# A change to a kernel

A Trainium2 kernel in raw Bass. Each change is traced through the code before it is run; then its result is given, and at the end why.

## The inputs

From the reference program:

~~~python
D_MODEL = 1024
BATCH = 1
SEQ = 256
DEPTH = 2
N_MIXERS = 2
MLA_HEADS = 8
MLA_Q_RANK = 384
MLA_KV_RANK = 256
MLA_NOPE_DIM = 128
MLA_ROPE_DIM = 64
MLA_V_DIM = 128
ROPE_THETA = 10000.0
MOBA_HEADS = 8
MOBA_HEAD_DIM = D_MODEL // MOBA_HEADS
MOBA_BLOCK = 256
MOBA_TOP_K = 3
REL_BUCKETS = 32
REL_MAX_DISTANCE = 1024
D_FF = 4 * D_MODEL
Q_BLOCK = 128
RMS_EPS = 1e-6
N_MLA_LAYERS = (DEPTH + 1) // 2
N_MOBA_LAYERS = DEPTH // 2
DEPTH_2 = 1
GRID_W = 64
CTX_LEN = 256
EPS = 1e-6
NA_HEADS = 8
HEAD_DIM = 64
NA_WIDTH = NA_HEADS * HEAD_DIM
NA_ROWS = 8
NA_COLS = 16
SSD_HEADS = 8
SSD_HEAD_DIM = 64
SSD_WIDTH = SSD_HEADS * SSD_HEAD_DIM
SSD_GROUPS = 2
SSD_STATE = 128
SSD_CONV = 3
SSD_CHUNK = 128
GN = SSD_GROUPS * SSD_STATE
XBC_WIDTH = SSD_WIDTH + 2 * GN
MIX_WIDTH = NA_WIDTH + SSD_WIDTH
IN_WIDTH = 3 * NA_WIDTH + SSD_WIDTH + XBC_WIDTH + 2 * SSD_HEADS
D_FF_2 = 2816
FFN_CONV = 3
_drawn_inputs = setup_inputs
def setup_inputs(seed=0):
    out = dict(first_inputs(seed))
    for name, value in second_inputs(seed + 1).items():
        if name != "x":
            out[name + "_2"] = value
    return out
def setup_inputs(seed=0):
    import zlib
    import numpy as np
    out = dict(_drawn_inputs(seed))
    spreads = {}
    factors = {'mla_q_a_norm': 5.154,
     'mla_kv_a_norm': 3.461,
     'mla_q_nope_norm': 5.835,
     'mla_q_rope_norm': 8.0,
     'mla_k_nope_norm': 7.248,
     'mla_k_rope_norm': 8.0,
     'moba_q_norm': 8.0,
     'moba_k_norm': 8.0,
     'ctx_2': 5.284,
     'ada_b_2': 4.563,
     'norm1_w_2': 3.671,
     'rpb_2': 8.0,
     'ssd_conv_b_2': 57.518,
     'a_log_2': 3.469,
     'ssd_d_2': 64.0,
     'ssd_norm_w_2': 5.502,
     'norm2_w_2': 3.37,
     'ffn_conv_b_2': 35.345}
    for name, (base, spread) in spreads.items():
        noise = np.random.default_rng([zlib.crc32(name.encode()), seed]).standard_normal(out[name].shape)
        drawn = base * np.exp(spread * noise) if base else spread * noise
        out[name] = __import__('jax').numpy.asarray(drawn.astype(out[name].dtype))
    for name, factor in factors.items():
        out[name] = (out[name] * factor).astype(out[name].dtype)
    return out
~~~

## The kernel

This version passes the check below. Parts that the changes do not touch are left out, as marked.

~~~python
import math
from contextlib import ExitStack
import numpy as np
import concourse.bass as bass
from concourse import mybir
F32 = mybir.dt.float32
F32R = mybir.dt.float32r
I32 = mybir.dt.int32
ALU = mybir.AluOpType
ACT = mybir.ActivationFunctionType
AX = mybir.AxisListType
P = 128
T = 256
D = 1024
KD = D // P
# ... lines 16 to 23 left out
KF2 = FF2 // P
# ... lines 25 to 27 left out
COLS = dict(attn_norm=16, mlp_norm=16, c_norm=5, q_nope=1, k_nope=1, moba_q=1, moba_k=1, norm1=8, norm2=8,
            ada_cols=32, conv_w=24, conv_b=8, fconv_w=3 * KF2, fconv_b=KF2, ssd_norm=4, c=8, c_ctx=8)
ROWS = dict(q_rope=ROPE, k_rope=ROPE, dt_bias=16, a_log=16, ssd_d=8)
CONSTS = dict(ident=128, upto=256, since=256, after=128, before=128, ones=128, causal=384, grid=128, inv_freq=32)
# ... lines 32 to 45 left out
def alternate(steps):
    seq = [(0, 0), (0, 1), (1, 0)]
    for s in range(1, steps):
        seq += [(0, s + 1)] if s + 1 < steps else []
        seq.append((1, s))
    return seq
# ... lines 52 to 58 stand in the diff
    small, at = {}, 0
    for name, n in SMALL:
        small[name] = at
        at += n
    chunk, unit, down = 0, 0, 0
    first_chunk, first_unit, released = {}, {}, []
    for name, n, units, group in GEMMS:
        first_chunk[name], first_unit[name] = chunk, unit
        if name in MLPS:
            for is_down, step in alternate(n // 2):
                if not is_down:
                    released.append(("gemm", unit + up_step(name, step) + 1))
# ... lines 71 to 73 left out
                else:
                    released.append(("small", small[MLPS[name]] + 4))
        else:
            per = units * group // n
            for j in range(n):
                if (j + 1) % group:
                    down += 1
                    released.append(("down", down))
                else:
                    released.append(("gemm", unit + per * (j // group + 1)))
        chunk += n
        unit += units
# ... lines 86 to 91 stand in the diff
        if name == "z":
            first_unit["na_o"], first_unit["y"] = unit, unit + 2
            unit += 6
# ... lines 95 to 101 stand in the diff
HID0 = dict(mlp0=0, mlp1=16, glu=32)
RAW = ("m0", "h1", "m1")
HC_ORDER = (2, 3, 0, 1)
def causal_order():
    seq = [("S", 0), ("S", 1), ("S", 2)]
    for h in range(H):
# ... lines 108 to 140 left out
def program(nc, weights, x_in, ctx_in, cols_in, rows_in, consts_in, pos_col_in, t5_pos_in, t5_cols_in, rpb_in, gates_dram,
            final_dram, t5_dram, out):
    with ExitStack() as stack:
        def sbuf(name, shape, dt=F32):
            return stack.enter_context(nc.sbuf_tensor(name, shape, dt))
        def sem(name):
            return stack.enter_context(nc.semaphore(name))
# ... lines 148 to 153 left out
        gates = sbuf("gates", [P, 2, D])
# ... lines 155 to 158 left out
        stat = sbuf("stat", [P, 384])
# ... lines 160 to 186 left out
        xn = view(work, 4096, 2, D)
        part = view(arena, 4096, 16, 512)
        ident = const("ident")
# ... lines 190 to 226 left out
        final = arena[:, 8192:8192 + D]
        raw_down = view(arena, 4096, 2, D)
# ... lines 229 to 238 left out
        def act_pair(which, k, a, n):
            return tuple(acts[:, which, p, k * T + a:k * T + a + n] for p in range(2))
        x_in_sb = sem("x_loaded")
        ctx_in_sb = sem("ctx_loaded")
        params_in, consts_in_sb = sem("params_loaded"), sem("consts_loaded")
        zeros_ready = sem("zero_rows_ready")
        rpb_loaded = sem("rpb_loaded")
        w_loaded = [sem(f"w_loaded{i}") for i in range(2)]
        hi_ready, lo_ready = sem("w_hi_ready"), sem("w_lo_ready")
# ... lines 248 to 253 stand in the diff
        t5_pos_sb, t5_inds, t5_evicted = sem("t5_params_loaded"), sem("t5_indicators"), sem("t5_evicted")
        t5_stored = [sem(f"t5_rows_stored{i}") for i in range(2)]
        t5_bias_in = sem("t5_bias_loaded")
        gemm_free = [sem(f"gemm_free{i}") for i in range(4)]
        small_ready = sem("small_ready")
        small_free = [sem(f"small_free{i}") for i in range(4)]
# ... lines 260 to 262 left out
        x_added, x_sq = sem("gated_product_added"), sem("x_squares_summed")
# ... lines 264 to 270 left out
        means_ready, roots_ready = sem("means_ready"), sem("roots_ready")
# ... lines 272 to 277 left out
        out_ready, stored = sem("out_ready"), sem("stored")
        def gbank(u):
            return ps[u % 4]
        def sbank(u):
            return ps[4 + u % 4]
        def gemm_out(eng, u, i=None):
            eng.wait_ge(gemm_ready, u + 1 if i is None else 4 * i + (u + 1))
        def gemm_gone(eng, u):
            eng.wait_ge(gemm_free[u % 4], u // 4 + 1)
        def small_out(eng, u):
            eng.wait_ge(small_ready, u + 1)
        def small_gone(eng, u):
            eng.wait_ge(small_free[u % 4], u // 4 + 1)
# ... lines 291 to 293 left out
            def step(self, ins):
                ins.then_inc(self.sem, 1)
                self.n += 1
            def settle(self):
                self.eng.wait_ge(self.sem, self.n + self.turn)
# ... lines 299 to 309 left out
        def released(eng, c, i=None, per=0):
            kind, value = RELEASED[c]
            semaphore = {"gemm": gemm_ready, "down": down_used, "small": small_ready}[kind]
            eng.wait_ge(semaphore, value if i is None else per * i + value)
# ... lines 314 to 325 left out
        def value_of(name, n, a=0, m=2):
            at = (0 if name == "hx" else 2048) + 512 * n + T * a
            return att[:, at:at + T * m]
# ... lines 329 to 332 left out
        def _(sp):
            sp.dma_start(x[:, :, :], x_in).then_inc(x_in_sb, 16)
            def load(name, j, i=None, pitch=0):
                c = GC[name] + j
                w, at = weights[name], j
                if c >= 2:
                    sp.wait_ge(lo_ready, c - 1 if i is None else pitch * i + (c - 1))
                src = w[at] if i is None else w[pitch * i + at]
                sp.dma_start(raw[:, c % 2, 0:w.shape[2]], src).then_inc(w_loaded[c % 2], 16)
# ... lines 342 to 356 left out
            sp.dma_start(gates[:, :, :].rearrange("p a b -> p (a b)"), gates_dram).then_inc(gates_in, 16)
# ... lines 358 to 362 left out
            sp.wait_ge(gemm_ready, GU["mlp1"])
            sp.dma_start(ctx, ctx_in).then_inc(ctx_in_sb, 16)
            load_mlp("mlp1", 3, 3)
            sp.wait_ge(ada_used, 24)
            sp.dma_start(bias[:, :], rpb_in).then_inc(rpb_loaded, 16)
# ... lines 368 to 375 left out
            sp.wait_ge(gemm_ready, GU["out"])
            sp.dma_start(final, final_dram).then_inc(final_in, 16)
            def load_down(step, i=None):
                if i is not None or step >= 2:
                    sp.wait_ge(down_lo, step - 1 if i is None else 4 * i + (step - 1))
                w = weights["glu_down"]
                sp.dma_start(raw_down[:, step % 2, :], w[step] if i is None else w[4 * i + step])\
                    .then_inc(down_loaded[step % 2], 16)
            sp.wait_ge(normed, 5)
# ... lines 385 to 388 left out
            with sp.Fori(0, 4) as i:
                for step in range(2, 6):
                    load_down(step, i)
                    load("glu", step + 2, i, 4)
            load_down(18)
            load("glu", 20)
            load_down(19)
            load("glu", 21)
# ... lines 397 to 403 stand in the diff
        def _(pool):
            pool.memset(half[:, :], -0.5).then_inc(pool_step, 1)
            pool.wait_ge(pool_step, 1)
            def roots(first, last):
                for n in range(first, last):
                    a, b = ROOTS[n]
                    pool.wait_ge(means_ready, n + 1)
                    pool.tensor_tensor(stat[:, a:b], stat[:, a:b], half[:, 0:b - a], ALU.pow).then_inc(roots_ready, 1)
# ... lines 412 to 414 left out
            roots(0, 5)
# ... lines 416 to 418 left out
            roots(5, 6)
            for n in range(8):
# ... lines 421 to 426 left out
                for m, (dst, a, b) in enumerate(sums):
                    if m > 1:
                        pool.wait_ge(pool_step, CTX0 + 7 * (n // 2) + 3 * (n % 2) + m)
                    pool.tensor_tensor(dst, a, b, ALU.add).then_inc(pool_step, 1)
# ... lines 431 to 433 left out
            roots(6, 8)
            pool.wait_ge(small_ready, SU["att1"] + 24)
            for j in (12, 13):
                ada_load(j, bias)
            roots(8, 10)
# ... lines 439 to 441 left out
            roots(10, 11)
# ... lines 443 to 446 left out
            small_out(pool, SU["cb"] + 1)
            pool.memset(nqT[1][0:64], 0.0).then_inc(zeros_ready, 1)
            pool.wait_ge(zeros_ready, 3)
            roots(11, len(ROOTS))
        @block.tensor
        def _(pe):
            def small_start(u):
                if u >= 4:
                    pe.wait_ge(small_free[u % 4], u // 4)
            def gemm_start(u, i=None):
                if u >= 4:
                    pe.wait_ge(gemm_free[u % 4], u // 4 if i is None else i + u // 4)
            def weights_in(c, i=None, pitch=0):
                pe.wait_ge(lo_ready, c + 1 if i is None else pitch * i + (c + 1))
# ... lines 461 to 466 left out
            def flip(u, pieces, large=False):
                (gemm_start if large else small_start)(u)
                for at, src in pieces:
                    k, m = src.shape[0], src.shape[1]
                    ins = pe.transpose((gbank if large else sbank)(u)[0:m, at:at + k], src, ident[0:k, 0:k])
                ins.then_inc(gemm_ready if large else small_ready, 1)
            def rows_to_cols(name):
                for t in range(2):
                    pe.wait_ge(normed, t + 1)
# ... lines 476 to 487 stand in the diff
                flip(SU[name] + n, [(P * f, x[:, t, (4 * half + f) * P:(4 * half + f + 1) * P]) for f in range(4)])
            def rows_units(c, u, kts, width, piece, lhs, group=1, i=None, pitch=0, between=None):
                pieces = range(0, width, piece)
                for g in range(group):
                    weights_in(c + g, i, pitch)
                    w = slot(c + g, kts, width)
                    for m, a in enumerate(pieces):
                        for t in range(len(lhs)):
# ... lines 496 to 498 left out
                            for k in range(kts):
                                ins = product(gbank(n)[:, 0:piece], lhs[t](kts * g + k),
# ... lines 501 to 519 left out
            def rows_of(which, kts=0):
                return [lambda k, t=t: act_pair(which, kts + k, t * P, P) for t in range(2)]
            def cols_unit(c, u, feats, which, i=None, pitch=0, start_=True):
                w = slot(c, KD, 256)
                gemm_start(u, i)
                for n, (f, wh) in enumerate(zip(feats, which)):
# ... lines 526 to 539 left out
            def mlp(name, norm, steps, tiles, turns, after=None, then=None):
                c0, u0, d0 = GC[name], GU[name], SU[MLPS[name]]
# ... lines 542 to 548 left out
                def down(n, s, i=None):
                    weights_in(c0 + n, i, 8)
                    pe.wait_ge(act_lo, LO0[name] + s + 1 if i is None else 4 * i + (LO0[name] + s + 1))
                    w = slot(c0 + n, tiles, D)
                    for half_ in range(2):
                        for t in range(2):
# ... lines 555 to 560 left out
                            if i is None and s == steps - 1:
                                ins.then_inc(small_ready, 1)
# ... lines 563 to 581 left out
            def t5_products(b):
                pe.wait_ge(t5_inds, b + 1)
                for n in range(6):
# ... lines 585 to 588 left out
                    pe.matmul(sbank(u)[0:32, :], t5w[:, 1, :], ind, start=False, stop=True).then_inc(small_ready, 1)
            def causal_attention(name, scores, value, count):
                for kind, h in seq_c:
# ... lines 592 to 599 left out
                    else:
# ... lines 601 to 604 left out
                        pe.matmul(sbank(u)[:, P:T], value(1, h), pt[:, T:384], start=False, stop=True)\
                            .then_inc(small_ready, 1)
# ... lines 607 to 638 left out
            def scores0(u, h):
# ... lines 640 to 644 left out
                pe.matmul(b[:, T:384], qpT[a:a + 64, h // 2, 0:P], kpT[a:a + 64, 0:P], start=False, stop=True)\
                    .then_inc(small_ready, 1)
# ... lines 647 to 680 left out
            def scores1(u, h):
                b = sbank(u)
                pe.matmul(b[:, 0:T], q1T[:, h, P:T], k1T[:, h, :], start=True, stop=True)
                pe.matmul(b[:, T:384], q1T[:, h, 0:P], k1T[:, h, 0:P], start=True, stop=True)\
                    .then_inc(small_ready, 1)
# ... lines 686 to 711 left out
            pe.wait_ge(act_lo, LO["hc"] - 2)
# ... lines 713 to 715 left out
            pe.wait_ge(act_lo, LO["hc"])
# ... lines 717 to 730 left out
            for j in range(2):
# ... lines 732 to 734 left out
                if j == 0:
# ... lines 736 to 740 left out
                    ins.then_inc(small_ready, 1)
# ... lines 742 to 748 left out
            def cumulative():
# ... lines 750 to 756 left out
                pe.matmul(b[0:16, T:T + P], dA(0), const("since", P, P), start=False, stop=True).then_inc(small_ready, 1)
            def cumulative_columns():
# ... lines 759 to 763 left out
                ins.then_inc(small_ready, 1)
# ... lines 765 to 772 left out
                ins.then_inc(small_ready, 1)
            def context_states():
                small_gone(pe, SU["xsrow"] + 4)
                pe.wait_ge(xw_ready, 4)
                for d in range(2):
# ... lines 778 to 783 left out
                    ins.then_inc(small_ready, 1)
            def state_products():
                for g in range(2):
# ... lines 787 to 791 left out
                    ins.then_inc(small_ready, 1)
# ... lines 793 to 831 left out
            for kind, i in seq_w:
                if kind == "S":
# ... lines 834 to 838 left out
                    pe.matmul(sbank(u)[:, 0:T], ident, bias[:, (8 * t + h) * T:(8 * t + h + 1) * T],
                              start=False, stop=True).then_inc(small_ready, 1)
# ... lines 841 to 857 left out
                elif kind == "G":
                    u = window_unit(kind, i)
                    small_start(u)
                    for d in range(2):
                        ins = pe.matmul(sbank(u)[:, d * T:(d + 1) * T], repeated(ident, 8 * d + i, P),
                                        cum_rows[:, d * T:(d + 1) * T], start=True, stop=True)
                    ins.then_inc(small_ready, 1)
                elif kind == "Y":
# ... lines 866 to 870 left out
                    for t, parts in enumerate(([(0, 0), (384, 0), (512, 1)], [(128, 0), (256, 1), (640, 1)])):
                        for m, (at, tile) in enumerate(parts):
                            ins = pe.matmul(gbank(yu + t)[:, i * 64:(i + 1) * 64], wm[:, at:at + P],
# ... lines 874 to 878 left out
                elif kind == "F":
                    t, d = i // 2, i % 2
                    u = window_unit(kind, i)
                    small_start(u)
# ... lines 883 to 885 left out
                    ins.then_inc(small_ready, 1)
                else:
                    if i == 0:
                        pe.wait_ge(normed, 5)
                    flip(window_unit(kind, i), [(T * a + P * t, yrow[:, t, (2 * i + a) * P:(2 * i + a + 1) * P])
                                                for a in range(2) for t in range(2)])
            for n in range(2):
                small_gone(pe, window_unit("T", n))
# ... lines 894 to 901 stand in the diff
                    first_up(GC["glu"], GU["glu"], "m2", 2, 1)
                    return
                cols_unit(GC["glu"] + s, GU["glu"] + s, (0, 1), (0, 0), i)
            def down(s, i=None):
# ... lines 906 to 924 stand in the diff
                    up(s + 1, i)
                    down(s, i)
            down(KF2 - 1)
        @block.scalar
        def _(act):
            act.dma_start(post[:, :], t5_pos_in).then_inc(t5_pos_sb, 16)
# ... lines 931 to 935 left out
            def copy(out_, in_, scale=None):
                if scale is None:
                    return act.activation(out_, in_, ACT.Copy)
                return act.activation(out_, in_, ACT.Copy, scale=scale)
            def split_hi(c, i=None, pitch=0):
                loads = 16 * (c // 2 + 1)
                act.wait_ge(w_loaded[c % 2], loads if i is None else 8 * pitch * i + loads)
# ... lines 943 to 949 left out
            def empty(u, dst, n=512, scale=None, a=0):
                gemm_out(act, u)
                src = gbank(u)[:, a:a + n]
                copy(dst, src, scale).then_inc(gemm_free[u % 4], 1)
            def small_empty(u, dst, n=512, scale=None):
                small_out(act, u)
                copy(dst, sbank(u)[:, 0:n], scale).then_inc(small_free[u % 4], 1)
# ... lines 957 to 960 left out
            def pair_empty(u, dst, scale=None):
                small_out(act, u)
                copy(dst, halves(u), scale).then_inc(small_free[u % 4], 1)
            def cols_hi(name, which=0, ns=range(4)):
                for n in ns:
                    k, t = place(name, n)
                    if which:
                        gemm_gone(act, GU[name] + n)
                    else:
# ... lines 970 to 976 stand in the diff
                    two_hi(name, n)
            def x_squares(units, ns, small=False, gated=None):
                for n in ns:
                    if gated is None:
                        (small_gone if small else gemm_gone)(act, units + n)
                    else:
                        act.wait_ge(x_added, gated + n + 1)
                    t, a = n % 2, 512 * (n // 2)
                    act.activation(xn[:, t, a:a + 512], x[:, t, a:a + 512], ACT.Square,
                                   accum_out=stat[:, 72 + n:73 + n]).then_inc(x_sq, 1)
            def norm_second_tile(root):
                act.wait_ge(roots_ready, root)
                copy(xn[:, 1, :], x[:, 1, :], stat[:, 1:2]).then_inc(x_normed[1], 1)
            def project_to_x(name, gated=None):
                for j in range(4):
                    if j < 3:
                        used(GC[name] + j)
                    if j % 2:
                        x_squares(GU[name], (j - 1, j), gated=gated)
            def project_and_cols(name, to):
                used(GC[name])
                used(GC[name] + 1)
                x_squares(GU[name], range(2))
# ... lines 1000 to 1002 left out
                x_squares(GU[name], range(2, 4))
# ... lines 1004 to 1018 left out
            def t5_evict(b):
                for n in range(6):
# ... lines 1021 to 1024 left out
                    act.activation(t5_rows(b)[:, 512 * n:512 * (n + 1)], sbank(u)[0:32, :], ACT.Identity,
                                   bias=t5c[0:32, 65:66]).then_inc(small_free[u % 4], 1)
# ... lines 1027 to 1062 left out
            for name, dst, each, per in (("mla_uq", q0, 192, 2), ("mla_ukv", kv, 256, 4)):
                for m in range(8):
# ... lines 1065 to 1073 left out
                    act.activation(sq, src, ACT.Square).then_inc(sq_ready, 1)
                    copy(dst[:, t, 2 * each * p:2 * each * (p + 1)], gbank(u)[:, 0:2 * each])\
                        .then_inc(gemm_free[u % 4], 1)
# ... lines 1077 to 1086 left out
            def causal_attention(name, count):
                def probabilities(h):
                    b = h % 2
                    act.wait_ge(max_ready, count + h + 1)
                    for tile, a, n in ((1, 0, 256), (0, 256, 128)):
                        ins = act.activation(att[:, 1024 + 512 * b + a:1024 + 512 * b + a + n],
                                             att[:, 512 * b + a:512 * b + a + n], ACT.Exp,
                                             bias=stat[:, 56 + 2 * b + tile:57 + 2 * b + tile],
                                             accum_out=stat[:, 60 + 2 * b + tile:61 + 2 * b + tile])
# ... lines 1096 to 1118 left out
            def square_relu(name, beside=None, peel=0):
                def hidden(s, i=None):
                    u = GU[name] + up_step(name, s)
                    act.activation(relu_t[:, s % 2, :], gbank(u)[:, :], ACT.Relu).then_inc(gemm_free[u % 4], 1)
                    act.wait_ge(gemm_free[u % 4], u // 4 + 1 if i is None else i + (u // 4 + 1))
                    hi = acts[:, 1, 0, 512 * (s % 2):512 * (s % 2) + 512]
                    if name == "mlp0":
                        act.activation(hi, relu_t[:, s % 2, :], ACT.Square).then_inc(hidden_hi, 1)
                        return
                    act.activation(square_t[:, s % 2, :], relu_t[:, s % 2, :], ACT.Square).then_inc(squared, 1)
                    act.wait_ge(squared, s + 1 if i is None else 4 * i + (s + 1))
# ... lines 1130 to 1150 left out
            act.wait_ge(roots_ready, 7)
            c0, u0 = GC["qkv"], GU["qkv"]
            with act.Fori(0, 2) as i:
                for j in range(4):
                    used(c0 + j, i, 4)
                    for m in range(j - 1, j + 1) if j % 2 else ():
# ... lines 1157 to 1161 left out
                        copy(qkv[:, m % 2, bass.ds(i * 1024 + 512 * (m // 2), 512)], gbank(u)[:, :],
                             stat[:, m % 2:m % 2 + 1])\
                            .then_inc(gemm_free[u % 4], 1)
# ... lines 1165 to 1219 left out
            act.activation(tmp(7), sbank(u)[:, 0:64], ACT.Exp).then_inc(small_free[u % 4], 1)
# ... lines 1221 to 1223 left out
            for j in range(2):
# ... lines 1225 to 1229 left out
                copy(nkT[:, 2 * j:2 * j + 2, T:2 * T], gbank(u)[:, :].rearrange("p (a b) -> p a b", a=2))\
                    .then_inc(gemm_free[u % 4], 1)
# ... lines 1232 to 1235 left out
            for n in range(2):
# ... lines 1237 to 1239 left out
                copy(pair(nqT[1], n)[64:128], halves(u)[64:128], 0.125).then_inc(small_free[u % 4], 1)
# ... lines 1241 to 1243 left out
            for t in range(2):
                u = GU["z"] + t
                gemm_out(act, u)
                act.activation(sz[:, t, :], gbank(u)[:, :], ACT.Silu).then_inc(gemm_free[u % 4], 1)
            def pair_out(p):
                u = pair_unit(p)
                gemm_out(act, u)
                copy(acts[:, 1, 0, p * T:(p + 1) * T], gbank(u)[:, 0:T]).then_inc(out_hi, 1)
            for i in range(2 * H + 1):
                if i < 2 * H:
                    u = window_unit("S", i)
                    act.wait_ge(max_ready, 2 * H + i + 1)
                    act.activation(att[:, 1024 + 512 * (i % 2):1536 + 512 * (i % 2)], sbank(u)[:, :], ACT.Exp,
                                   bias=stat[:, 56 + i % 2:57 + i % 2], accum_out=stat[:, 60 + i % 2:61 + i % 2])\
                        .then_inc(small_free[u % 4], 1)
                if 2 <= i < H + 2:
                    h = i - 2
                    small_gone(act, window_unit("G", h))
                    act.activation(E[h % 2], E[h % 2], ACT.Exp).then_inc(seg_exp, 1)
                if i:
                    h, t = (i - 1) // 2, (i - 1) % 2
                    u = window_unit("P", i - 1)
                    small_out(act, u)
                    copy(view(att, 2048 + 1024 * (h % 2), 4, T)[:, :, t * P:(t + 1) * P], halves(u, 4, P))\
                        .then_inc(small_free[u % 4], 1)
                if i >= 6 and i % 4 == 2:
                    pair_out(i // 4 - 1)
            for n in range(2):
                u = window_unit("T", n)
                small_out(act, u)
# ... lines 1274 to 1281 left out
            modulated_hi("m2")
            used(GC["out"] + 3)
            def glu(s, i=None):
                u, b, k = GU["glu"] + s, s % 2, 0 if i is None else i
                w = cols[:, bass.ds(12 * k + (CA["fconv_w"] + 3 * s + 1), 1)]
                bb = cols[:, bass.ds(4 * k + (CA["fconv_b"] + s), 1)]
                released(act, GC["glu"] + s, i, 4)
                act.activation(gact[:, b, :], gbank(u)[:, 0:T], ACT.Identity, scale=w, bias=bb).then_inc(glu_mid, 1)
                if s + 2 < KF2:
                    split_hi(GC["glu"] + s + 2, i, 4)
                act.wait_ge(glu_taps, 4 * k + (s + 1))
# ... lines 1293 to 1299 stand in the diff
            glu(0)
            with act.Fori(0, 4) as i:
                for s in range(1, 5):
# ... lines 1303 to 1309 stand in the diff
            step, settle = st.step, st.settle
            roots = []
            def means_of(at, widths):
                a = at
                for n, width in widths:
                    ins = v.tensor_scalar(stat[:, a:a + n], stat[:, a:a + n], 1.0 / width, EPS, ALU.mult, ALU.add)
                    a += n
                    if (n, width) != widths[-1] or a - at != sum(w[0] for w in widths):
                        step(ins)
                ins.then_inc(means_ready, 1)
                roots.append((at, a))
                assert roots[-1] == ROOTS[len(roots) - 1]
            def inverse_rms(at, widths):
                means_of(at, widths)
                v.wait_ge(roots_ready, len(roots))
            def sum_squares(src, junk, at):
                step(v.tensor_tensor_reduce(out=junk, in0=src, in1=src, scale=1.0, scalar=0.0, op0=ALU.mult,
                                            op1=ALU.add, accum_out=stat[:, at:at + 1]))
            def norm_rows(src, dst, junk):
# ... lines 1329 to 1331 left out
                inverse_rms(0, [(2, D)])
                for t in range(2):
                    v.tensor_scalar(dst[:, t, :], src[:, t, :], stat[:, t:t + 1], None, ALU.mult).then_inc(normed, 1)
            def means_of_x(norm):
                v.wait_ge(x_sq, 4 * norm)
                step(v.tensor_tensor(stat[:, 0:2], stat[:, 72:74], stat[:, 74:76], ALU.add))
                settle()
                means_of(0, [(2, D)])
            def sum_squares_of_x(norm):
                means_of_x(norm)
                v.wait_ge(roots_ready, len(roots))
            def squared_root(root):
                v.wait_ge(roots_ready, root)
                step(v.tensor_tensor(stat[:, 4:6], stat[:, 0:2], stat[:, 0:2], ALU.mult))
                settle()
            def norm_x(norm):
                sum_squares_of_x(norm)
                v.tensor_scalar(xn[:, 0, :], x[:, 0, :], stat[:, 0:1], None, ALU.mult).then_inc(x_normed[0], 1)
            def split_lo(c, i=None, pitch=0):
                v.wait_ge(hi_ready, c + 1 if i is None else pitch * i + (c + 1))
# ... lines 1352 to 1360 left out
            def cols_scale(name, n, gain, shift=None, large=False):
                u, (k, _) = (GU if large else SU)[name] + n, place(name, n)
                free = (gemm_free if large else small_free)[u % 4]
                dst = quarters_of(n)
                (gemm_out if large else small_out)(v, u)
                src = (gbank if large else sbank)(u)[:, :].rearrange("p (a b) -> p a b", a=4)
                g = spread(gain[:, k:k + 4], 1, P)
                if shift is None:
                    v.tensor_tensor(dst, src, g, ALU.mult).then_inc(free, 1)
                else:
                    step(v.tensor_tensor(dst, src, g, ALU.mult))
                    settle()
                    v.tensor_tensor(dst, dst, spread(shift[:, k:k + 4], 1, P), ALU.add).then_inc(free, 1)
            def cols_lo(name, n, which=0):
                k, t = place(name, n)
                v.wait_ge(act_hi, HI0[name] + n + 1)
                v.tensor_tensor(tokens_of(which, 1, k, t), quarters_of(n), tokens_of(which, 0, k, t).bitcast(F32),
# ... lines 1378 to 1382 left out
                    if n < 4:
                        cols_scale(name, n, gain, shift)
                    if n:
                        cols_lo(name, n - 1)
            def two_lo(name, n, hi, which=0):
                v.wait_ge(act_hi, hi)
# ... lines 1389 to 1403 stand in the diff
                        two_values(name, n, gain, shift)
                    if n:
                        two_lo(name, n - 1, HI0[name] + n)
            def scaled_lo(name, n, k0, tiles, gain, hi):
                u = SU[name] + n
                v.wait_ge(act_hi, hi)
# ... lines 1410 to 1416 left out
                ins.then_inc(small_free[u % 4], 1)
            def add_scaled(u, n):
                half, t = n // 2, n % 2
                dst = x[:, t, 512 * half:512 * (half + 1)]
                small_out(v, u)
                v.scalar_tensor_tensor(dst, sbank(u)[:, :], stat[:, 4 + t:5 + t], dst, ALU.mult, ALU.add)\
                    .then_inc(small_free[u % 4], 1)
            def add_units(units, ns, small=False, gate=None):
                free, bank = (small_free, sbank) if small else (gemm_free, gbank)
                for n in ns:
                    u, half, t = units + n, n // 2, n % 2
                    dst = x[:, t, 512 * half:512 * (half + 1)]
                    (small_out if small else gemm_out)(v, u)
                    if gate is None:
                        v.tensor_tensor(dst, bank(u)[:, :], dst, ALU.add).then_inc(free[u % 4], 1)
                    else:
                        tm = att[:, 512 * n:512 * (n + 1)]
                        v.tensor_tensor(tm, bank(u)[:, :], gates[:, gate, 512 * half:512 * (half + 1)], ALU.mult)\
                            .then_inc(free[u % 4], 1)
                for n in ns:
                    (small_gone if small else gemm_gone)(v, units + n)
                if gate is not None:
                    for n in ns:
                        half, t = n // 2, n % 2
                        dst = x[:, t, 512 * half:512 * (half + 1)]
                        v.tensor_tensor(dst, dst, att[:, 512 * n:512 * (n + 1)], ALU.add).then_inc(x_added, 1)
                    v.wait_ge(x_added, 4 * gate + max(ns) + 1)
# ... lines 1444 to 1484 left out
            def t5_indicator(b):
                if b:
                    v.wait_ge(small_ready, SU["t5b"] + 6 * (b - 1) if b > 1 else SU["t5a"] + 6)
# ... lines 1488 to 1534 left out
            v.tensor_scalar(cosines, cosines, math.pi / 2, None, ALU.add).then_inc(angles, 1)
# ... lines 1536 to 1575 left out
            def scale_q_nope(t):
                if t == 0:
                    v.wait_ge(roots_ready, 3)
# ... lines 1579 to 1600 left out
            for n in range(16):
# ... lines 1602 to 1615 left out
                v.tensor_reduce(stat[:, at:at + 2], sq[:, :, 0:NOPE], AX.X, ALU.add).then_inc(sq_used, 1)
# ... lines 1617 to 1633 left out
            v.wait_ge(roots_ready, 4)
            scale_k_nope(0)
            v.wait_ge(roots_ready, 5)
            scale_k_nope(1)
            used(GC["mla_ukv"] + 1)
            def causal_attention(name, scale, bias_of, count):
                def logits(h):
# ... lines 1641 to 1644 left out
                    v.scalar_tensor_tensor(lg, sbank(u)[:, 0:384], scale, bias_of(h), ALU.mult, ALU.add)\
                        .then_inc(small_free[u % 4], 1)
# ... lines 1647 to 1659 left out
                def head_lo(h):
                    u = SU[name] + unit_c[("O", h)]
                    v.wait_ge(out_hi, count + h + 1)
                    v.tensor_tensor(acts[:, 1, 1, h * T:(h + 1) * T], sbank(u)[:, 0:T],
                                    acts[:, 1, 0, h * T:(h + 1) * T].bitcast(F32), ALU.subtract)\
                        .then_inc(small_free[u % 4], 1)
# ... lines 1666 to 1675 left out
            def square_relu(name):
                def hidden(s, i=None):
                    u, b = GU[name] + s, s % 2
                    if name == "mlp0":
                        v.wait_ge(gemm_free[u % 4], u // 4 + 1 if i is None else i + (u // 4 + 1))
                        step(v.tensor_tensor(square_t[:, b, :], relu_t[:, b, :], relu_t[:, b, :], ALU.mult))
                        settle()
                    v.wait_ge(hidden_hi, HID0[name] + s + 1 if i is None else 4 * i + (HID0[name] + s + 1))
# ... lines 1684 to 1688 left out
            def ada_half(layer, n, i=None):
# ... lines 1690 to 1693 left out
                chunk, half_ = 6 * layer + j // 2, j % 2
                land = bias if layer else att
                v.wait_ge(ada_in[half_], 32 * k + 16 * (chunk + 1))
# ... lines 1697 to 1712 left out
            def gate_out(u, g):
                gemm_out(v, u)
                dst = gates[:, g // 2, 512 * (g % 2):512 * (g % 2) + 512]
                v.tensor_tensor(dst, gbank(u)[:, :], dst, ALU.add).then_inc(gemm_free[u % 4], 1)
            def modulation(layer, n):
# ... lines 1718 to 1721 left out
                if layer == 0:
                    step(v.tensor_tensor(adac[:, 0:16], gbank(u)[:, 0:16], col("ada_cols", 0, 16), ALU.add))
                    v.tensor_tensor(adac[:, 32:48], gbank(u)[:, 16:32], col("ada_cols", 0, 16), ALU.add)\
                        .then_inc(gemm_free[u % 4], 1)
                else:
                    v.tensor_tensor(adac[:, 16:32], gbank(u)[:, 0:16], col("ada_cols", 16, 16), ALU.add)\
                        .then_inc(gemm_free[u % 4], 1)
# ... lines 1729 to 1754 left out
            with v.Fori(0, 2) as i:
                for j in range(4):
                    used(GC["qkv"] + j, i, 4)
                    for m in range(j - 1, j + 1) if j % 2 else ():
                        v.wait_ge(sq_ready, 4 * i + (17 + m))
                        sq = att[:, 512 * (m % 2):512 * (m % 2) + 512].rearrange("p (a b) -> p a b", a=4)
                        v.tensor_reduce(stat[:, bass.ds(8 * i + (8 + 16 * (m % 2) + 4 * (m // 2)), 4)], sq, AX.X,
                                        ALU.add).then_inc(sq_used, 1)
# ... lines 1763 to 1812 left out
            v.tensor_copy(cum, gbank(u)[0:16, :]).then_inc(gemm_free[u % 4], 1)
            conv_units = [(GU["xs"] + f, xsT[:, f, :], 2) for f in range(4)] \
                + [(GU["bc"] + g, BT[:, g, :], 2) for g in range(2)] + [(GU["bc"] + 2 + g, CT[:, g, :], 1) for g in range(2)]
            def outer_taps(n):
# ... lines 1817 to 1825 left out
                v.scalar_tensor_tensor(y[:, :, 0:T - 1], src[:, :, 1:T], col("conv_w", 3 * n + 2, 1), y[:, :, 0:T - 1],
                                       ALU.mult, ALU.add).then_inc(gemm_free[u % 4], 1)
# ... lines 1828 to 1831 left out
            v.tensor_tensor(z_.rearrange("p (a b) -> p a b", a=4), sbank(u)[:, 0:64].rearrange("p (a b) -> p a b", a=4),
                            spread(row("dt_bias"), 0, 4), ALU.add).then_inc(small_free[u % 4], 1)
# ... lines 1834 to 1836 left out
            v.tensor_scalar(uz, ez, 1.0, None, ALU.add).then_inc(sp_u, 1)
# ... lines 1838 to 1858 left out
            def rotate(n):
# ... lines 1860 to 1863 left out
                for k, (a, r) in enumerate(((0, 0), (1, 1), (1, 0), (0, 1))):
                    ins = v.tensor_tensor(tm[k], src[:, :, 32 * a:32 * a + 32],
                                          spread(grid[:, 64 * t + 32 * r:64 * t + 32 * r + 32], 0, heads_), ALU.mult)
                    if k == 3:
                        ins.then_inc(gemm_free[u % 4], 1)
# ... lines 1869 to 1881 left out
            v.tensor_copy(cum, sbank(u)[0:16, :]).then_inc(small_free[u % 4], 1)
# ... lines 1883 to 1885 left out
            v.tensor_copy(stat[:, 256:320], sbank(u)[:, 0:64]).then_inc(small_free[u % 4], 1)
# ... lines 1887 to 1907 left out
            for g in range(2):
# ... lines 1909 to 1917 left out
                v.tensor_tensor(cbm[:, g, 640:768], b[:, 384:512], since, ALU.mult).then_inc(small_free[u % 4], 1)
# ... lines 1919 to 1935 left out
            def pair_lo(p):
                u = pair_unit(p)
                v.wait_ge(out_hi, 2 * H + p + 1)
                v.tensor_tensor(acts[:, 1, 1, p * T:(p + 1) * T], gbank(u)[:, 0:T],
                                acts[:, 1, 0, p * T:(p + 1) * T].bitcast(F32), ALU.subtract)\
                    .then_inc(gemm_free[u % 4], 1)
            parts = ((0, 256, 0, 0), (256, 384, 128, 1), (384, 512, 256, 0), (512, 768, 256, 1))
            def decay(h):
# ... lines 1944 to 1951 left out
                for n, (a, e, src, t) in enumerate(parts):
# ... lines 1953 to 1955 left out
                    if n == 3:
                        ins.then_inc(small_free[u % 4], 1)
# ... lines 1958 to 1978 left out
            def carried_rows(n):
# ... lines 1980 to 1984 left out
                v.tensor_tensor(heads(tm), heads(sbank(u)[:, :]), spread(stat[:, c:c + 8], 1, 64), ALU.mult)\
                    .then_inc(small_free[u % 4], 1)
# ... lines 1987 to 1989 left out
            def gated_rows(t):
# ... lines 1991 to 1993 left out
                v.tensor_tensor(yrow[:, t, :], gbank(u)[:, :], yrow[:, t, :], ALU.add).then_inc(gemm_free[u % 4], 1)
# ... lines 1995 to 2002 left out
            def rows_scaled():
                v.wait_ge(roots_ready, len(roots))
# ... lines 2005 to 2032 left out
            for n in range(2):
# ... lines 2034 to 2042 left out
                ins.then_inc(small_free[u % 4], 1)
# ... lines 2044 to 2046 left out
            modulated_lo("m2", adac[:, 56:64], adac[:, 16:24])
            v.wait_ge(act_lo, LO["m2"])
            used(GC["out"] + 3)
            def glu(s, i=None):
                u, b, k = GU["glu"] + s, s % 2, 0 if i is None else i
                v.wait_ge(glu_mid, 4 * k + (s + 1))
                for tap in (0, 2):
                    w = cols[:, bass.ds(12 * k + (CA["fconv_w"] + 3 * s + tap), 1)]
                    y = gact[:, b, 1:T] if tap == 0 else gact[:, b, 0:T - 1]
                    src = gbank(u)[:, 0:T - 1] if tap == 0 else gbank(u)[:, 1:T]
                    if tap:
                        settle()
                    ins = v.scalar_tensor_tensor(y, src, w, y, ALU.mult, ALU.add)
# ... lines 2060 to 2063 left out
                if s + 2 < KF2:
                    split_lo(GC["glu"] + s + 2, i, 4)
                v.wait_ge(glu_act, 4 * k + (s + 1))
                v.tensor_tensor(prod_t[:, b, :], gbank(u)[:, T:2 * T], gact[:, b, :], ALU.mult)\
                    .then_inc(gemm_free[u % 4], 1)
                v.wait_ge(hidden_hi, 4 * k + (HID0["glu"] + s + 1))
                v.tensor_tensor(acts[:, 1, 1, 512 * b:512 * b + T], prod_t[:, b, :],
                                acts[:, 1, 0, 512 * b:512 * b + T].bitcast(F32), ALU.subtract).then_inc(act_lo, 1)
# ... lines 2072 to 2077 stand in the diff
                for s in range(1, 5):
                    glu(s, i)
# ... lines 2080 to 2091 stand in the diff
    large = exact + (np.log(n.astype(np.float32) / np.float32(exact)) / np.float32(math.log(1024 / exact))
                     * np.float32(BUCKETS - exact)).astype(np.int32)
    bucket = np.where(n < exact, n, np.minimum(large, BUCKETS - 1))
    return np.array([0] + [n[bucket >= b][0] for b in range(1, BUCKETS)], np.float32)
def constants():
    i = np.arange(P)
# ... lines 2098 to 2103 left out
    put("ident", np.eye(P))
# ... lines 2105 to 2216 left out
~~~

## The check

Each version is built for the chip and then run in the instruction-level simulator with its race detector on. The run must end, and the outputs must be finite and agree with the reference within bounds. A version can fail by a data race, a semaphore race, a deadlock, NaN or inf, wrong values, a read of memory that it has not written, or a refusal by the build. The simulator fills memory that was never written with NaN and refuses most reads of bytes that still belong to an earlier tile.

## Change 1, to the kernel above

~~~diff
--- before.py
+++ after.py
@@ -52,7 +52,7 @@
 SMALL = [("t5a", 6), ("h0", 4), ("t5b", 18), ("cT", 3), ("kpe", 1), ("qn", 4), ("qp", 2), ("kn", 4), ("att0", 24), ("m0", 4), ("d0", 4),
          ("h1", 4), ("q1", 4), ("k1", 4), ("att1", 24), ("m1", 4), ("d1", 4), ("hx", 4), ("dtrow", 1),
          ("cum", 1), ("cumcol", 1), ("later", 1), ("xsrow", 5), ("state", 2), ("cb", 2),
-         ("nq", 2), ("nk", 2), ("na", 46), ("m2", 4), ("d2", 4)]
+         ("nq", 2), ("nk", 2), ("na", 46), ("d2", 4)]
 def up_step(name, step):
     return step + 4 if (name, step) == ("mlp1", 15) else step
 def plan():
@@ -86,6 +86,9 @@
         if name == "mlp0":
             first_unit["ada0"] = unit
             unit += 3
+        if name == "out":
+            first_unit["m2"] = unit
+            unit += 4
         if name == "mlp1":
             first_unit["ada1"], first_unit["hc"] = unit + 4, unit - 1
             unit += 7
@@ -95,7 +98,7 @@
     return first_chunk, first_unit, released, small
 MLPS = {"mlp0": "d0", "mlp1": "d1"}
 GC, GU, RELEASED, SU = plan()
-ROOTS = [(0, 2), (2, 8), (8, 40), (40, 48), (48, 56), (0, 2), (0, 2), (8, 40), (0, 2), (0, 2), (0, 2), (0, 2), (0, 2), (0, 2)]
+ROOTS = [(0, 2), (2, 8), (8, 40), (40, 48), (48, 56), (0, 2), (0, 2), (8, 40), (0, 2), (0, 2), (0, 2), (0, 2), (0, 2), (0, 1), (1, 2)]
 HI0 = dict(h0=0, cT=4, m0=7, h1=11, m1=15, hc=19, hx=23, yT=27, m2=29)
 LO = dict(h0=4, m0=8, h1=28, m1=32, hc=52, hx=56, m2=60)
 LO0 = dict(mlp0=8, mlp1=32, glu=60)
@@ -248,6 +251,7 @@
         gemm_ready, down_used = sem("gemm_ready"), sem("chunk_used")
         out_hi, hidden_hi, glu_taps = sem("head_out_hi_ready"), sem("hidden_hi_ready"), sem("glu_outer_taps")
         down_loaded = [sem(f"glu_down_loaded{i}") for i in range(2)]
+        down_gated = sem("glu_down_gated")
         down_hi, down_lo, glu_used = sem("glu_down_hi"), sem("glu_down_lo"), sem("glu_down_used")
         act_hi, act_lo = sem("activation_hi_ready"), sem("activation_lo_ready")
         final_in, gates_in = sem("final_loaded"), sem("gates_loaded")
@@ -397,7 +401,7 @@
             load_down(20)
             load_down(21)
             for t in range(2):
-                sp.wait_ge(out_ready, t + 1)
+                sp.wait_ge(out_ready, 2 * (t + 1))
                 sp.dma_start(out[:, t, :], xn[:, t, :]).then_inc(stored, 16)
             sp.wait_ge(stored, 32)
         @block.gpsimd
@@ -476,12 +480,12 @@
                     for half in range(2):
                         flip(SU[name] + 2 * t + half,
                              [(P * f, xn[:, t, (4 * half + f) * P:(4 * half + f + 1) * P]) for f in range(4)])
-            def pairs_to_cols(name, norm):
+            def pairs_to_cols(name, norm, large=False):
                 for t in range(2):
                     pe.wait_ge(x_normed[t], norm)
                 for n in range(4):
-                    flip(SU[name] + n, [(T * a + P * t, xn[:, t, (2 * n + a) * P:(2 * n + a + 1) * P])
-                                        for a in range(2) for t in range(2)])
+                    flip((GU if large else SU)[name] + n, [(T * a + P * t, xn[:, t, (2 * n + a) * P:(2 * n + a + 1) * P])
+                                                           for a in range(2) for t in range(2)], large)
             def flip_x(name, units, n, small=False):
                 half, t = n // 2, n % 2
                 (small_gone if small else gemm_gone)(pe, units + n)
@@ -894,8 +898,14 @@
             for p in range(4):
                 gemm_gone(pe, pair_unit(p))
             rows_gemm("out", 4, 4, 512, 512, rows_of(1), 2)
-            pairs_to_cols("m2", 2)
             d0 = SU["d2"]
+            for half_ in range(2):
+                for t in range(2):
+                    u = d0 + 2 * half_ + t
+                    small_start(u)
+                    pe.wait_ge(x_added, 2 * half_ + t + 1)
+                    pe.matmul(sbank(u)[:, :], ident, x[:, t, 512 * half_:512 * half_ + 512], start=True, stop=False)
+            pairs_to_cols("m2", 2, True)
             def up(s, i=None):
                 weights_in(GC["glu"] + s, i, 4)
                 if i is None and s == 0:
@@ -906,19 +916,17 @@
                 pe.wait_ge(act_lo, LO0["glu"] + s + 1 if i is None else 4 * i + (LO0["glu"] + s + 1))
                 pe.wait_ge(down_lo, s + 1 if i is None else 4 * i + (s + 1))
                 at = 2 * (s % 2)
-                for half_ in range(2):
-                    for t in range(2):
+                for t in range(2):
+                    for half_ in range(2):
                         ins = product(sbank(d0 + 2 * half_ + t)[:, :], act_pair(1, at, t * P, P),
                                       tuple(split_down[:, p, 512 * half_:512 * half_ + 512] for p in range(2)),
-                                      i is None and s == 0, i is None and s == KF2 - 1)
+                                      False, i is None and s == KF2 - 1)
                         if i is None and s == KF2 - 1:
                             ins.then_inc(small_ready, 1)
                 if i is not None or s < KF2 - 1:
                     ins.then_inc(glu_used, 1)
             up(0)
             up(1)
-            for u in range(d0, d0 + 4):
-                small_start(u)
             down(0)
             with pe.Fori(0, 5) as i:
                 for s in range(1, 5):
@@ -970,7 +978,8 @@
                         small_gone(act, SU[name] + n)
                     copy(tokens_of(which, 0, k, t), quarters_of(n)).then_inc(act_hi, 1)
             def two_hi(name, n, which=0):
-                (gemm_gone if which else small_gone)(act, (GU if which else SU)[name] + n)
+                large = name in ("hc", "m2")
+                (gemm_gone if large else small_gone)(act, (GU if large else SU)[name] + n)
                 copy(two_of(which, 0, n), value_of(name, n)).then_inc(act_hi, 1)
             def modulated_hi(name):
                 for n in range(4):
@@ -1293,7 +1302,7 @@
                 act.activation(gact[:, b, :], gact[:, b, :], ACT.Silu).then_inc(glu_act, 1)
                 act.wait_ge(gemm_free[u % 4], u // 4 + 1 + k)
                 copy(acts[:, 1, 0, 512 * b:512 * b + T], prod_t[:, b, :]).then_inc(hidden_hi, 1)
-                act.wait_ge(down_loaded[b], 32 * k + 16 * (s // 2 + 1))
+                act.wait_ge(down_gated, 4 * k + s + 1)
                 if s:
                     act.wait_ge(glu_used, 4 * k + s)
                 copy(split_down[:, 0, :], raw_down[:, b, :]).then_inc(down_hi, 1)
@@ -1303,7 +1312,12 @@
                     glu(s, i)
             for s in range(17, KF2):
                 glu(s)
-            x_squares(SU["d2"], range(4), gated=4)
+            for t in range(2):
+                for half_ in range(2):
+                    n, a = 2 * half_ + t, 512 * half_
+                    act.wait_ge(small_ready, SU["d2"] + 2 * t + half_ + 1)
+                    act.activation(xn[:, t, a:a + 512], sbank(SU["d2"] + n)[:, :], ACT.Square,
+                                   accum_out=stat[:, 72 + n:73 + n]).then_inc(x_sq, 1)
         @block.vector
         def _(v):
             st = Steps(v, dve_step)
@@ -1389,15 +1403,16 @@
                 v.tensor_tensor(two_of(which, 1, n), value_of(name, n), two_of(which, 0, n).bitcast(F32), ALU.subtract)\
                     .then_inc(act_lo, 1)
             def two_values(name, n, gain, shift, which=0):
-                u = (GU if which else SU)[name] + n
-                (gemm_out if which else small_out)(v, u)
+                large = name in ("hc", "m2")
+                u = (GU if large else SU)[name] + n
+                (gemm_out if large else small_out)(v, u)
                 for a in range(2):
                     f = 2 * n + a
-                    ins = v.tensor_scalar(value_of(name, n, a, 1), (gbank if which else sbank)(u)[:, T * a:T * (a + 1)],
+                    ins = v.tensor_scalar(value_of(name, n, a, 1), (gbank if large else sbank)(u)[:, T * a:T * (a + 1)],
                                           gain[:, f:f + 1], shift[:, f:f + 1], ALU.mult, ALU.add)
                     if a == 0:
                         step(ins)
-                ins.then_inc((gemm_free if which else small_free)[u % 4], 1)
+                ins.then_inc((gemm_free if large else small_free)[u % 4], 1)
             def modulated_lo(name, gain, shift):
                 for n in range(5):
                     if n < 4:
@@ -2072,6 +2087,13 @@
                 v.wait_ge(down_hi, 4 * k + (s + 1))
                 v.tensor_tensor(split_down[:, 1, :], raw_down[:, b, :], split_down[:, 0, :].bitcast(F32), ALU.subtract)\
                     .then_inc(down_lo, 1)
+                if s + 1 < KF2:
+                    gate_down(s + 1, i)
+            def gate_down(s, i=None):
+                b, k = s % 2, 0 if i is None else i
+                v.wait_ge(down_loaded[b], 32 * k + 16 * (s // 2 + 1))
+                v.tensor_tensor(raw_down[:, b, :], raw_down[:, b, :], gates[:, 1, :], ALU.mult).then_inc(down_gated, 1)
+            gate_down(0)
             glu(0)
             with v.Fori(0, 4) as i:
                 st.enter(i, 4)
@@ -2080,12 +2102,25 @@
             st.leave(4)
             for s in range(17, KF2):
                 glu(s)
-            add_units(SU["d2"], range(4), small=True, gate=1)
-            sum_squares_of_x(6)
+            def mean_of_tile(t):
+                v.wait_ge(x_sq, 26 + 2 * t)
+                step(v.tensor_tensor(stat[:, t:t + 1], stat[:, 72 + t:73 + t], stat[:, 74 + t:75 + t], ALU.add))
+                settle()
+                means_of(t, [(1, D)])
+                return len(roots)
+            def rows_out(t, half_):
+                u, a = SU["d2"] + 2 * half_ + t, 512 * half_
+                v.scalar_tensor_tensor(xn[:, t, a:a + 512], sbank(u)[:, :], stat[:, t:t + 1], final[:, a:a + 512],
+                                       ALU.mult, ALU.mult).then_inc(out_ready, 1)
+            root = mean_of_tile(0)
             v.wait_ge(final_in, 16)
-            for t in range(2):
-                v.scalar_tensor_tensor(xn[:, t, :], x[:, t, :], stat[:, t:t + 1], final, ALU.mult, ALU.mult)\
-                    .then_inc(out_ready, 1)
+            v.wait_ge(roots_ready, root)
+            rows_out(0, 0)
+            root = mean_of_tile(1)
+            rows_out(0, 1)
+            v.wait_ge(roots_ready, root)
+            rows_out(1, 0)
+            rows_out(1, 1)
 def t5_thresholds():
     n = np.arange(1, 4096)
     exact = BUCKETS // 2
~~~

### Trace

1. The hunks, in order.
 - SMALL loses `("m2", 4)`, so SU["d2"] moves down by four.
 - plan() gives "m2" four gemm units after "out", so GU["glu"] and RELEASED move up by four.
 - ROOTS: the last (0, 2) becomes (0, 1), (1, 2).
 - New semaphore `down_gated`.
 - sync: the output stores wait for out_ready 2 and 4.
 - tensor: `pairs_to_cols` takes `large`; four identity matmuls put x into the d2 banks before the m2 transposes; down() runs t outside half_ with start False, and the old small_start loop goes.
 - scalar: two_hi picks its banks by name; glu waits for down_gated; the final squares read PSUM and write xn, stat 72..75 and x_sq.
 - vector: two_values picks its banks by name; gate_down multiplies raw_down by gates[:, 1, :]; the tail becomes mean_of_tile and rows_out.

2. Small units. The SMALL entries up to and including "na" sum to 185, so d2 is units 185 to 188, in banks ps[5], ps[6], ps[7], ps[4]. `small_start(185)` waits for small_free[1] >= 46, and units 1, 5, ..., 181 are 46 units. For 188 the wait is small_free[0] >= 47, met by units 0, ..., 184. Everything waited for is an "na" unit or older. small_ready stands at 185 before the last down, since the m2 flips now increment gemm_ready. The last down brings it to 186 through 189 in the order (t0,h0), (t0,h1), (t1,h0), (t1,h1). The scalar wait `SU["d2"] + 2 * t + half_ + 1` gives the same order. This agrees.

3. Gemm units. `flip(..., large)` waits on gemm_free and increments gemm_ready four times; two_values frees the four banks; two_hi waits `gemm_gone`. All use GU["m2"]. Glu units move by exactly four, so their banks are unchanged, and the waits written in `u // 4` follow. RELEASED is computed after the insertion, since "out" has to precede "glu" for glu to move with it; the GEMMS list is left out. The `which` to name change keeps hc on gemm banks and moves m2 there. No mismatch in the printed lines.

4. Is x final when PE reads it? The wait is `x_added >= 2 * half_ + t + 1`. add_units increments x_added in the order of n = 2 * half + t, with gate 0 giving 1 to 4. The old gated=4 for gate 1 confirms that four come from "out". After the change nothing later in the printed lines writes x, as the gate 1 add is gone. Of PE's work, the vector work for "out" needs only the out products, already issued, so there is no cycle.

5. Accumulation. Each identity matmul has start=True over the full 512 columns of its own bank, and every product after it has start False. The Trainium skill's page on PSUM says a matmul without the first flag adds where the written bit is set, so down adds onto x. A plain fp32 matmul with ident as stationary operand is already made on `bias`. The result is x + act @ (W * gate), because gates hold one factor per output column and W's free axis is that same column.

6. gate_down, counted by hand. Step 0 waits down_loaded[0] >= 16. In glu(0), gate_down(1) waits down_loaded[1] >= 16. In the loop with i = 2, s = 3, step 4 of the iteration is step 12: b = 0, value 64 + 16 * 3 = 112, and step 12 is the seventh load of buffer 0, 7 * 16 = 112. With i = 3, s = 4, step 17 waits 96 + 48 = 144 = 9 * 16. The last is gate_down(21), made in glu(20); glu(21) makes none. down_gated is s + 1 when step s is gated, and the scalar wait is `4 * k + s + 1`. This agrees.

7. Could vector block at the end of glu(s) on load_down(s + 1)? That load waits for down_lo >= s, posted in glu(s - 1). The sync queue ahead of it holds load("glu", s + 2), which needs the low part of glu chunk s, made in glu(s - 2). For the first two, the pre-loop sync lines are left out. The scalar copy of step s needs down_gated s + 1, posted at the end of the previous glu. No cycle here. The vector read for the low part follows down_hi, which follows the gating, so read-after-write is ordered. Gating step s + 1 touches the other buffer.

8. PSUM banks in the tail. Scalar squares bank (t, half_) after its ready increment, and vector rows_out is meant to read it after the squares of that tile. Tile 0 and tile 1 use different banks, so PE work on tile 1 does not meet reads of tile 0. xn, overwritten by the squares, was last read by the m2 transposes, far earlier; whether split_down shares work with xn is left out.

9. ROOTS and means. means_of(0, [(1, D)]) appends (0, 1), then means_of(1, ...) appends (1, 2), matching the table and its assert. The pool loop `roots(11, len(ROOTS))` gains one trip and one means_ready wait, which the second call supplies. Output counts: two rows_out per tile, out_ready 2 then 4.

10. x_sq. mean_of_tile begins with `v.wait_ge(x_sq, 26 + 2 * t)`: 26 for tile 0, 28 for tile 1. What does x_sq reach? The old tail was `sum_squares_of_x(6)`, whose means_of_x waits `v.wait_ge(x_sq, 4 * norm)`, that is 24. The old `x_squares(SU["d2"], range(4), gated=4)` was the last scalar code and gave the last four increments. For a wait of 24 to cover them in the passing version, the count had to be 20 before them and 24 after. A count of 24 before them would let vector read stat 72..75 while scalar was still writing it.

11. Is another source possible? Six norms of four increments each agree with the argument 6: m0, h1, m1, hx, m2 and the final one. The new scalar tail also gives four `.then_inc(x_sq, 1)`, one for each n. No other hunk touches x_sq. So the count goes 21, 22 for tile 0 and 23, 24 for tile 1, then stops. The waits that fit would be 22 and 24. A wait for 26 is never met.

12. What follows from that wait: vector stops in mean_of_tile(0) before means_ready is raised. Pool waits at the first of its two last roots, and sync waits for out_ready 2. Scalar and PE have finished, so nothing can raise x_sq further. This happens on every schedule.

13. Weighing. Unit numbers, gating, seeding and banks come out consistent in the printed lines. Unseen lines could hide an overlap of xn with glu buffers, which is only possible. The x_sq wait exceeds the total deduced from the passing tail, which is certain given that tail. The forecast is a run that does not end, stuck at the first mean of the final norm.

Verdict before the run: it deadlocks (chance of passing: 4 in 100).

### Result

The version deadlocked.

~~~text
DeadlockException: Deadlock detected!
simulate(): machine quiescent with 9 timeline(s) still parked — deadlock:
  The program has branches, so an instruction said to be still to come may never run.
  Core 0: DVE is stuck at I-8074 (TensorTensor, kernel.py:2107): x_squares_summed (Sem146) is 24 and must be >= 26. Everything found on this core that adds to it has run; ACT I-6277 (Activation, kernel.py:1319) is the last in program order.
  Core 0: PL is stuck at I-624 (TensorTensor, kernel.py:415): means_ready (Sem162) is 13 and must be >= 14. DVE I-8076 (TensorScalarPtr, kernel.py:1329) would add 1, but comes 1 instruction after I-8074, where DVE is stuck; 1 more instruction would add to it.
  Core 0: PE is stuck at I-8096 (EventSemaphore, just after kernel.py:470): barrier_Pool_Activation_PE_DVE_SP_release (Sem97) is 0 and must be >= 1. PL I-8103 (EventSemaphore) would add 4, but comes 5 instructions after I-624, where PL is stuck.
  Core 0: ACT is stuck at I-8094 (EventSemaphore, just after kernel.py:1319): barrier_Pool_Activation_PE_DVE_SP_release (Sem97) is 0 and must be >= 1. PL I-8103 (EventSemaphore) would add 4, but comes 5 instructions after I-624, where PL is stuck.
  Core 0: SP is stuck at I-488 (DMACopy, kernel.py:405): out_ready (Sem180) is 0 and must be >= 2. D
~~~

## Trying a fix

Steps 10 and 11 found this fault: DVE at I-8074 needs x_squares_summed 26, but ACT's last adder, I-6277, leaves 24. PL's wait for means_ready 14 follows from that. A repair can count 22 and 24, in the consumer's wait, because scalar's four increments are right.

~~~diff
--- before.py
+++ after.py
@@ -2104,5 +2104,5 @@
                 glu(s)
             def mean_of_tile(t):
-                v.wait_ge(x_sq, 26 + 2 * t)
+                v.wait_ge(x_sq, 22 + 2 * t)
                 step(v.tensor_tensor(stat[:, t:t + 1], stat[:, 72 + t:73 + t], stat[:, 74 + t:75 + t], ALU.add))
                 settle()
~~~

The waits become 22 and 24, the counts after each tile's two squares, so both means and their roots can proceed. Counts for means_ready, roots_ready and out_ready fit. The new risk is memory: tile 0's squares write xn while the last down still reads split_down for tile 1, and the layout of split_down is left out. Separate storage looks more likely than an overlap, so a pass is favoured. Chance of passing: 76 in 100.

The patched version passed the check.

The pass confirms that 22 and 24 are the counts to wait for, and that xn and split_down do not clash in the simulator, where the forecast guessed at a left-out layout; the patched version was not run on a chip. The patch cures the fault: each sum still waits for its own tile's squares. It gives up no part of the change and keeps the per-tile tail. The risk of a clash was not new with the patch, as the try said: the patch leaves the squares as they were, and the count of 24 in the message shows that all four had already run in the deadlocked version. No run tested the other hunks alone.

## Why change 1 failed

The code gives the rule: a wait above the total of a semaphore's increments is never met, and a wait below the count that covers the reader's data can let the reader run early. Before the change, one wait at the full total stood after all four squares, so the threshold and the total matched.

A chip would hang too (not run): the Trainium skill's page on debugging hangs names an unsatisfiable set of semaphore waits as a cause.

The trace in hindsight. Steps 10 to 12 decided it, and they hold: the old wait of 24 fixes the total before the tail is recounted. Step 11's list of six norms is partly inference, because some callers of the squares are left out; the message's count confirms the total. Step 1 is too broad on RELEASED: only the gemm entries after "out" move up by four. Steps 3 and 7 rest in part on the GEMMS list and the pre-loop loads, which stay unseen. Step 8 left open a possible overlap of xn with split_down. The patched version, which differs from the failing one in that wait alone, passed, which settles these for the simulator.

To carry over. When a change replaces a tail that waits on a running semaphore with per-tile waits, recover the count before the tail from the old last wait and the old tail's increments, add the new increments, and check that no new threshold exceeds the sum and that each one covers what its reader needs.
